# A change to a kernel

A Trainium2 kernel in Tile for eight cores. Each change is traced through the code before it is run; then its result is given, and at the end why.

## The inputs

From the reference program:

~~~python
D_MODEL = 1024
BATCH = 1
SEQ = 512
DEPTH = 2
GRID_W = 64
CTX_LEN = 256
EPS = 1e-6
D_BRANCH = D_MODEL // 2
N_BRANCH = 3
HEAD_DIM = 64
ATT_HEADS = D_BRANCH // HEAD_DIM
ATT_KV_HEADS = ATT_HEADS // 4
WINDOW = 128
ATT_BLOCK = 128
ROPE_BASE = 10000.0
HG_DK = 128
HG_HEADS = D_BRANCH // HG_DK
HG_DV = D_BRANCH // HG_HEADS
HG_CHUNK = 64
MLP_CHUNK = 128
MLP_GROUP_DIM = 128
MLP_GROUPS = D_BRANCH // MLP_GROUP_DIM
D_FF = -(-8 * D_MODEL // (3 * 256)) * 256
IN_SPLITS = (ATT_HEADS * HEAD_DIM, ATT_KV_HEADS * HEAD_DIM, ATT_KV_HEADS * HEAD_DIM,
             D_BRANCH, D_BRANCH, D_BRANCH, D_BRANCH, D_BRANCH,
             D_BRANCH, D_BRANCH, N_BRANCH * D_MODEL)
D_IN = sum(IN_SPLITS)
kernel_name = "hybrid_gated_parallel_dit_block"
_drawn_inputs = setup_float32
def setup_float32(seed: int = 0) -> dict:
    key = jax.random.key(0)
    ks = jax.random.split(key, 24)
    nrm = lambda k, shape, s: jax.random.normal(k, shape, jnp.float32) * s
    D = D_MODEL
    return {
        'x': nrm(ks[0], (BATCH, SEQ, D), 1.0),
        'c': nrm(ks[1], (BATCH, D), 1.0),
        'ctx': nrm(ks[2], (BATCH, CTX_LEN, D), 1.0),
        'c_ctx': nrm(ks[3], (D,), 1.0),
        'w_ada': nrm(ks[4], (DEPTH, D, 6 * D), 0.5 * D ** -0.5),
        'b_ada': nrm(ks[5], (DEPTH, 6 * D), 0.02),
        'norm1_g': 1.0 + nrm(ks[6], (DEPTH, D), 0.02),
        'norm2_g': 1.0 + nrm(ks[7], (DEPTH, D), 0.02),
        'w_in': nrm(ks[8], (DEPTH, D, D_IN), D ** -0.5),
        'attn_sink': nrm(ks[9], (DEPTH, ATT_HEADS), 1.0),
        'hg_lb_logits': nrm(ks[10], (DEPTH, 2, D_BRANCH), 1.0),
        'hg_norm_g': 1.0 + nrm(ks[11], (DEPTH, D_BRANCH), 0.02),
        'mlp_v_norm_g': 1.0 + nrm(ks[12], (DEPTH, D_BRANCH), 0.02),
        'mlp_v_norm_b': nrm(ks[13], (DEPTH, D_BRANCH), 0.02),
        'mlp_ws': nrm(ks[14], (DEPTH, MLP_GROUPS, MLP_CHUNK, MLP_CHUNK), MLP_CHUNK ** -0.5),
        'mlp_bs': 1.0 + nrm(ks[15], (DEPTH, MLP_GROUPS, MLP_CHUNK), 0.02),
        'w_branch': nrm(ks[16], (DEPTH, N_BRANCH, D_BRANCH, D), D_BRANCH ** -0.5),
        'w_out': nrm(ks[17], (DEPTH, D, D), D ** -0.5),
        'w_ffn_gate': nrm(ks[18], (DEPTH, D, D_FF), D ** -0.5),
        'w_ffn_up': nrm(ks[19], (DEPTH, D, D_FF), D ** -0.5),
        'w_ffn_down': nrm(ks[20], (DEPTH, D_FF, D), D_FF ** -0.5),
        'final_norm_g': 1.0 + nrm(ks[21], (D,), 0.02),
    }
def setup_float32(seed=0):
    import zlib
    import numpy as np
    out = dict(_drawn_inputs(seed))
    spreads = {}
    factors = {'ctx': 3.551,
     'norm1_g': 5.764,
     'norm2_g': 6.793,
     'attn_sink': 8.0,
     'hg_lb_logits': 8.0,
     'hg_norm_g': 8.0,
     'mlp_v_norm_g': 8.0,
     'mlp_v_norm_b': 8.0,
     'mlp_bs': 8.0,
     'final_norm_g': 2.743}
    for name, (base, spread) in spreads.items():
        noise = np.random.default_rng([zlib.crc32(name.encode()), seed]).standard_normal(out[name].shape)
        drawn = base * np.exp(spread * noise) if base else spread * noise
        out[name] = __import__('jax').numpy.asarray(drawn.astype(out[name].dtype))
    for name, factor in factors.items():
        out[name] = (out[name] * factor).astype(out[name].dtype)
    return out
def setup_inputs():
    return {k: jnp.asarray(v).astype(jnp.bfloat16) for k, v in setup_float32(0).items()}
~~~

## The kernel

This version passes the check below. Parts that the changes do not touch are left out, as marked.

~~~python
import numpy as np
import ml_dtypes
import concourse.bass as bass
from concourse import mybir
BF = mybir.dt.bfloat16
F32 = mybir.dt.float32
ALU = mybir.AluOpType
ACT = mybir.ActivationFunctionType
AX = mybir.AxisListType
G8 = [list(range(8))]
ALL = ("core_a", "core_b", "hbm")
EPS = 1e-6
# ... lines 13 to 26 left out
def _consts():
    i = np.arange(128)
    I, Pp = i[:, None], i[None, :]
    lev, msk = [], []
# ... lines 31 to 49 left out
        lev.append(np.concatenate(blocks, axis=1))
        msk.append(np.concatenate(masks, axis=1))
    lev = np.stack(lev).astype(ml_dtypes.bfloat16)
# ... lines 53 to 82 left out
    return lev, msk, misc, cs
def kernel(tc, ins, outs):
# ... lines 85 to 97 left out
    with st:
        P1 = st.enter_context(tc.sbuf_pool(name="p1", bufs=1))
# ... lines 100 to 102 left out
        def bank(name, tag, dt=F32):
            return PS.tile([128, 512 if dt == F32 else 1024], dt, name=name, tag=tag, bufs=2)
        def bank2(name):
            return PS.tile([128, 2, 512], F32, name=name, tag="sp", bufs=1)
        def t1(shape, dt, name, **kw):
            return P1.tile(shape, dt, name=name, tag=name, **kw)
        def bc(ap, axis, shape):
            return ap.unsqueeze(axis).to_broadcast(shape)
        def hold(dma, on):
            if on is not None:
                tc.add_manual_dep(dma.ins, on.ins.name, mybir.DependencyInfo(mybir.DependencyClass.Sync, mybir.DependencyReason.DATA),
                                  reason="exchange first")
        mm = nc.tensor.matmul
        V = nc.vector
        A_ = nc.scalar
# ... lines 118 to 121 left out
        set_ln()
        xrow = P1.tile([96, 1024], BF, name="xrow", tag="g_d")
        nc.sync.dma_start(out=xrow[0:64, :], in_=ins["x"][0])
        nc.sync.dma_start(out=xrow[64:96, :], in_=ins["ctx"][0])
        vrow = t1([34, 128], BF, "vrow")
# ... lines 127 to 136 stand in the diff
        ADA = {"a": (0, 0, 2, "wbc", 16), "b": (0, 2048, 4, "SC", 66), "c": (1, 0, 6, "SA", 70)}
        wada = {}
        def load_ada(key, on=None):
            l, c0, nb, tg, _ = ADA[key]
            w = P1.tile([128, 8, nb * 128], BF, name=f"wada{key}", tag=tg)
            v = ins["w_ada"][l].rearrange("(k p) n -> p k n", p=128)
            hold(nc.sync.dma_start(out=w[:], in_=v[:, :, bass.ds(c0 + pid * (nb * 128), nb * 128)]), on)
            wada[key] = w
        load_ada("a")
        brow = P1.tile([1, 772], BF, name="brow", tag="vn")
# ... lines 147 to 149 left out
        def cols(l, dst, off, n, on=None):
            v = ins["w_in"][l].rearrange("(k p) n -> p k n", p=128)
            hold(nc.sync.dma_start(out=dst, in_=v[:, :, bass.ds(off, n)]), on)
        def load_winR(l, on=None):
            wr = P1.tile([128, 8, 384], BF, name=f"winR{l}", tag="winR")
            cols(l, wr[:, :, 256:384], 1280 + d_dir * 512 + d_hd * 128, 128, on)
            cols(l, wr[:, :, 128:256], 2304 + d_hd * 128, 128, on)
            wR[l] = wr
            if l == 1:
                load_winV(l, on)
        def load_winV(l, on=None):
            cols(l, wR[l][:, :, 64:128], 3840 + pid * 64, 64, on)
            cols(l, wR[l][:, :, 0:64], 640 + d_kv * 64, 64, on)
        def load_winA(l, on=None):
            wt = P1.tile([128, 8, 384], BF, name=f"winA{l}", tag="winA")
            cols(l, wt[:, :, 128:256], 768 + d_hd * 128, 128, on)
            if l == 0:
                load_winV(l, on)
            cols(l, wt[:, :, 0:64], pid * 64, 64, on)
            cols(l, wt[:, :, 64:128], 512 + d_kv * 64, 64, on)
            cols(l, wt[:, :, 256:320], 2816 + pid * 64, 64, on)
            cols(l, wt[:, :, 320:384], 3328 + pid * 64, 64, on)
            wA[l] = wt
        def load_winG(l, on=None):
# ... lines 174 to 176 left out
        load_winR(0)
        nc.sync.dma_start(out=wrow[32:36, :], in_=ins["b_ada"][0, bass.ds(2048 + pid * 512, 512)].rearrange("(k p) -> k p", p=128))
        nc.sync.dma_start(out=wrow[36:42, :], in_=ins["b_ada"][1, bass.ds(pid * 768, 768)].rearrange("(k p) -> k p", p=128))
        nc.sync.dma_start(out=wrow[0:16, :], in_=ins["norm2_g"][:].rearrange("l (k p) -> (l k) p", p=128))
        nc.sync.dma_start(out=wrow[16:24, :], in_=ins["hg_norm_g"][:].rearrange("l (k p) -> (l k) p", p=128))
        nc.sync.dma_start(out=wrow[24:32, :], in_=ins["final_norm_g"][:].rearrange("(k p) -> k p", p=128))
        bo = 0
        for (key, n) in (("mlp_bs", 128), ("mlp_v_norm_g", 64), ("mlp_v_norm_b", 64), ("hg_lb_logits", 128), ("attn_sink", 1)):
            for l in range(2):
                src_ = ins[key][l, 0] if key in ("mlp_bs", "hg_lb_logits") else ins[key][l]
# ... lines 187 to 189 left out
        for l in range(2):
            nc.sync.dma_start(out=wsr[:, l, :], in_=ins["mlp_ws"][l, 0])
        wbr = [[None] * 3, [None] * 3]
# ... lines 193 to 215 left out
        def load_wd(l, i, on):
            v = ins["w_ffn_down"][l].rearrange("(r x) n -> x r n", r=8)
            M = 128 if i < 2 else 96
# ... lines 219 to 236 left out
        for h in range(2):
            pt = bank(f"xt{h}", "b1", BF)
# ... lines 239 to 262 left out
        def ada(key):
            l, c0, nb, _, bo_ = ADA[key]
            ps = bank(f"ada{key}", "pt")
            for i in range(nb):
                for k in range(8):
                    mm(ps[:, 2 * i:2 * i + 2], wada[key][:, k, i * 128:(i + 1) * 128], scT[:, k, :], start=(k == 0), stop=(k == 7))
            mine = P1.tile([128, 2 * nb], F32, name=f"adam{key}", tag=f"adam{key}")
            V.tensor_tensor(mine[:].rearrange("p (i w) -> p i w", w=2), ps[:, 0:2 * nb].rearrange("p (i w) -> p i w", w=2),
                            bc(vv(bo_, nb), 2, [128, nb, 2]), ALU.add)
            allv = P1.tile([128, 8, 2 * nb], F32, name=f"adaa{key}", tag=f"adaa{key}")
            collect([([(allv[:], mine[:], "ag")], [allv[:]])], "ada")
            adav[key] = allv[:].rearrange("p r (i w) -> p (r i) w", w=2).rearrange("p (v j) w -> p v j w", j=8)
# ... lines 275 to 280 left out
        def ada_2(key):
# ... lines 282 to 285 left out
            V.scalar_tensor_tensor(A2[:], v[:, o + 2], 1.0, bc(n2g[l], 2, [128, 8, 2]), ALU.add, ALU.mult)
# ... lines 287 to 290 left out
        def warm(n):
            pz = bank("pz", "b1")
            for _ in range(n):
                mm(pz[:], ident, lev[:, 0:512], start=True, stop=True)
        def warm0(n):
            pz = bank("pz", "b1")
            for _ in range(n):
                mm(pz[:, 0:384], ident, misc[:, 256:640], start=True, stop=True)
# ... lines 299 to 305 left out
        def norm_rs(w):
            lo, hi, _ = SEG[w]
            n = hi - lo
            ps = bank("nps", "b1")
            for k in range(8):
                mm(ps[:, 0:n], onesD[:], sqt[w][:, k, :], start=(k == 0), stop=(k == 7))
# ... lines 312 to 314 left out
        def norm_xa(w, A):
# ... lines 316 to 318 left out
            V.tensor_tensor(xa[:], xT[:, :, lo:hi], bc(A[:, :, w], 2, [128, 8, n]), ALU.mult)
# ... lines 320 to 326 left out
        def norm_send(w, xa, B):
# ... lines 328 to 330 left out
            for a in range(0, 8, kn):
                V.tensor_tensor(xa[:, a:a + kn], xa[:, a:a + kn], bc(rst[w][:], 1, [128, kn, n]), ALU.mult)
                V.tensor_tensor(hs[:, a:a + kn], xa[:, a:a + kn], bc(B[:, a:a + kn, w], 2, [128, kn, n]), ALU.add)
# ... lines 334 to 337 left out
        for w in range(2):
            lo, hi, _ = SEG[w]
            n = hi - lo
            norm_rs(w)
            hs = P1.tile([128, 8, n], BF, name=f"hs{w}", tag=f"hs{w}")
# ... lines 343 to 348 stand in the diff
        def vv(off, n):
            return vT[:, off:off + n]
        n1g = [vv(18, 8), vv(26, 8)]
        n2g = [vv(34, 8), vv(42, 8)]
        fng = vv(58, 8)
        cth = t1([128, 16], F32, "cth")
        A_.activation(cth[:], vv(0, 16), ACT.Exp, scale=-1.0)
        V.tensor_scalar(cth[:], cth[:], UMAX, 1.0, ALU.min, ALU.add)
        V.reciprocal(cth[:], cth[:])
# ... lines 358 to 366 stand in the diff
        hgh = t1([128, 2, 4], F32, "hgh")
        def late_vectors():
            pv = bank("pv", "pt", BF)
            nc.tensor.transpose(pv[:, 0:42], wrow[:], ident[0:42, 0:42])
            V.tensor_copy(vT[:, 34:76], pv[:, 0:42])
            V.tensor_scalar(hgh[:].rearrange("p l h -> p (l h)"), vv(50, 8), 0.5, None, ALU.mult)
        hT = [hx0, hc0]
        first = None
        def modulate(w, k, eng):
            h_ = hT[w]
            a_, b_ = adaS[0]["A1"][:, k, w:w + 1], adaS[0]["B1"][:, k, w:w + 1]
            if eng == "v":
                return V.tensor_scalar(h_[:, k, :], h_[:, k, :], a_, b_, ALU.mult, ALU.add)
            return A_.activation(h_[:, k, :], h_[:, k, :], ACT.Identity, scale=a_, bias=b_)
# ... lines 381 to 386 left out
        def row_consts():
            for (o, n) in ((0, 512), (512, 256)):
                pb = bank("pbc", "b1")
                mm(pb[:, 0:n], ones1[:], brow[0:1, o:o + n], start=True, stop=True)
                V.tensor_copy(bcs[:, o:o + n], pb[:, 0:n])
        bsb = [bcs[:, 0:128], bcs[:, 128:256]]
        vgb = [bcs[:, 256:320], bcs[:, 320:384]]
        vbb = [bcs[:, 384:448], bcs[:, 448:512]]
        lbl = [bcs[:, 512:640], bcs[:, 640:768]]
        load_winA(0, first)
        lev = t1([128, 1153], BF, "lev")
        hold(nc.sync.dma_start(out=lev[:], in_=lev_d[bass.ds(d_dir, 1)].rearrange("a p n -> p (a n)")), first)
# ... lines 399 to 409 left out
        def lower_bound():
            V.tensor_tensor(lbd[:], lbl[0], lbl[1], ALU.subtract)
            A_.activation(lbd[:], lbd[:], ACT.Exp)
            V.tensor_scalar(lbd[:], lbd[:], UMAX, 1.0, ALU.min, ALU.add)
            V.reciprocal(lbv[:], lbd[:])
            V.tensor_scalar(olb[:], lbv[:], -1.0, 1.0, ALU.mult, ALU.add)
        vslot = [i + d_dir * (1 - 2 * i) for i in range(2)] + [2 + i + d_dir * (3 - 2 * i) for i in range(4)]
        QS = 0.5 * 128 ** -0.5
        def layer(l, hx, hc):
            need = l == 0
            S = adaS[l]
            W = 96 if need else 64
            LO = 0 if need else 2
            wr, wa = wR[l], wA[l]
            segs = SEG if need else SEG[:1]
# ... lines 425 to 428 left out
            kr = P1.tile([128, 6, 128], BF, name="kr", tag="kr")
            nhi = P1.tile([128, 6, 128], BF, name="nhi", tag="nhi")
            mark = {}
            def lhs(tt, k):
                return hc[:, k, 128 * tt:128 * tt + 128] if tt < 2 else hx[:, k, 128 * (tt - 2):128 * (tt - 1)]
            def rowp(tt, tag):
                ps = bank("rowp", tag)
                for t in (tt, tt + 1):
                    o = (t - tt) * 256
                    for k in range(8):
                        i_ = mm(ps[:, o:o + 256], lhs(t, k), wr[:, k, 128:384], start=(k == 0), stop=(k == 7))
                        mark.setdefault("first", i_)
                        if tt < 2:
                            mark.setdefault("ctx", i_)
                pv_ = ps[:].rearrange("p (t n) -> p t n", t=2)
                A_.activation(u[:, tt:tt + 2, :], pv_[:, :, 128:256], ACT.Exp, scale=-1.0)
                V.tensor_copy(rv[:, tt:tt + 2, 128:256], pv_[:, :, 0:128])
            def rowv(a, b, tag):
                ps = bank("rowv", tag)
                for t in range(a, b):
                    o = (t - a) * 128
                    for k in range(8):
                        mm(ps[:, o:o + 128], lhs(t, k), wr[:, k, 0:128], start=(k == 0), stop=(k == 7))
                return lambda: A_.copy(rv[:, a:b, 0:128], ps[:, 0:(b - a) * 128].rearrange("p (t n) -> p t n", n=128))
            def fgate(a, b):
# ... lines 454 to 456 left out
                if l == 1:
                    lu = P1.tile([128, 4, 128], F32, name="lu", tag="scr3", bufs=2)
                    V.tensor_tensor(lu[:, 0:n], u[:, a:b], bc(lbv[:], 1, [128, n, 128]), ALU.mult)
                A_.activation(e1[:, a:b], nl[:, a:b], ACT.Exp, scale=-1.0)
                if l == 1:
                    A_.activation(lu[:, 0:n], lu[:, 0:n], ACT.Ln, bias=1.0)
                    V.tensor_tensor(nl[:, a:b], nl[:, a:b], lu[:, 0:n], ALU.subtract)
                    V.tensor_tensor(e1[:, a:b], e1[:, a:b], bc(olb[:], 1, [128, n, 128]), ALU.mult)
                V.tensor_copy(nhi[:, a:b], nl[:, a:b])
                V.tensor_tensor(kr[:, a:b], u[:, a:b], e1[:, a:b], ALU.mult)
            def projx(w_, ct, tag):
                px = bank("px", tag) if isinstance(tag, str) else tag
                for k in range(8):
                    mm(px[:], w_[:, k, ct * 128:(ct + 1) * 128], hx[:, k, :], start=(k == 0), stop=(k == 7))
                return px
            def projc(w_, ct, tag):
                pc = bank("pc", tag) if isinstance(tag, str) else tag
                for k in range(8):
                    mm(pc[:, 0:256], w_[:, k, ct * 128:(ct + 1) * 128], hc[:, k, :], start=(k == 0), stop=(k == 7))
                return pc
            rowp(2, "pa")
            if need:
# ... lines 479 to 482 left out
            rowp(4, "pt")
            fgate(2, 6)
            rowp(0, "pa")
            qT = P1.tile([128, 768], BF, name="qT", tag="qT")
            tq = P1.tile([128, 768], F32, name="tq", tag="scr3", bufs=2)
            qp = bank2("qp")
            projx(wa, 1, qp[:, 0, :])
            ev_va = rowv(2, 6, "pt")
            if need:
# ... lines 492 to 497 stand in the diff
            def qtanh(a, b, h):
                A_.activation(tq[:, a:b], qp[:, h, 0:b - a], ACT.Tanh, scale=0.5)
            def qmul(a, b, h):
                V.scalar_tensor_tensor(qT[:, a:b], tq[:, a:b], 1.0, qp[:, h, 0:b - a], ALU.add, ALU.mult)
            qtanh(256, 768, 0)
            if need:
# ... lines 504 to 506 left out
            if not need:
                load_br(1, mark["ctx"])
                load_winG(1, mark["ctx"])
            stt = P1.tile([128, 12], F32, name="stt", tag="stt")
            sv = stt[:].rearrange("p (t w) -> p t w", w=2)
            cvv = rv[:, :, 64:128]
            sqf = P1.tile([128, 6, 64], F32, name="sqf", tag="scr3", bufs=2)
            A_.activation(sqf[:], cvv, ACT.Square)
            sta = P1.tile([128, 8, 12], F32, name="sta", tag="sta")
            px = projx(wa, 0, "pa")
            xc = P1.tile([128, 512], BF, name="xc", tag="xc")
# ... lines 518 to 529 stand in the diff
                for tt in range(a, b):
                    nc.tensor.transpose(pk[:, (tt - a) * 128:(tt - a + 1) * 128], kr[:, tt, :], ident)
                A_.copy(kT[:, a * 128:b * 128], pk[:, 0:(b - a) * 128])
# ... lines 533 to 560 stand in the diff
            g_src = P1.tile([128, 8, 3, W], BF, name=f"g_src{W}", tag="g_src")
            g_d = P1.tile([128, 8, 3, W], BF, name=f"g_d{W}", tag="g_d")
            o_d = P1.tile([128, 8, W], BF, name=f"o_d{W}", tag="o_d")
            ag_d = P1.tile([128, 9, 2, W], BF, name=f"ag_d{W}", tag="ag_d")
            c_d = P1.tile([128, 9, W], BF, name=f"c_d{W}", tag="c_d")
# ... lines 566 to 570 left out
            GP = nc.gpsimd
            def states():
                for (a, b) in ((2, 6), (0, 2)):
                    kvp = bank("kvp", "pt")
                    for tt in range(a, b):
                        mm(kvp[:, (tt - a) * 128:(tt - a + 1) * 128], ke[:, tt, :], rv[:, tt, 128:256], start=True, stop=True)
                    A_.copy(kvs[:, a:b, :], kvp[:, 0:(b - a) * 128].rearrange("p (t n) -> p t n", n=128))
            def states_rec():
                for i in range(6):
# ... lines 580 to 582 left out
                    if need or i >= 2:
                        GP.tensor_copy(Sin[:, bass.ds(ci, 1), :].rearrange("p a n -> p (a n)"), Sst[:, i, :])
                    if i < 5:
                        V.scalar_tensor_tensor(Sst[:, i + 1, :], Sst[:, i, :], Dt[:, bass.ds(ci, 1)],
                                               kvs[:, bass.ds(ci, 1), :].rearrange("p a n -> p (a n)"), ALU.mult, ALU.add)
            def f_bgcu(c):
                ps = projc(wa, 2, "b1") if c else projx(wa, 2, "b1")
                n, t0, lo, hi = (256, 0, 64, 96) if c else (512, 256, 0, 64)
                A_.copy(cuT[:, t0:t0 + n], ps[:, 0:n])
                A_.activation(tb[:, t0:t0 + n], ps[0:64, 0:n], ACT.Tanh, scale=0.5)
                GP.tensor_tensor(tb[:, t0:t0 + n], tb[:, t0:t0 + n], cuT[0:64, t0:t0 + n], ALU.mult)
                GP.tensor_tensor(ag_src[:, :, 1, lo:hi], tb[:, t0:t0 + n].rearrange("p (s w) -> p s w", s=8),
                                 cuT[0:64, t0:t0 + n].rearrange("p (s w) -> p s w", s=8), ALU.add)
            def f_gate(b, c):
                ps = projc(wG[l], b, "b1") if c else projx(wG[l], b, "b1")
                n, lo, hi = (256, 64, 96) if c else (512, 0, 64)
                A_.activation(g_src[:, :, b, lo:hi], ps[:, 0:n].rearrange("p (s w) -> p s w", s=8), ACT.Tanh, scale=0.5)
            def mlp_norm():
                sm = P1.tile([128, 6, 2], F32, name="sm", tag="sm")
                V.tensor_reduce(sm[:].rearrange("p t w -> p (t w)"), sta[:].rearrange("p r f -> p f r"), AX.X, ALU.add)
                V.tensor_scalar(sm[:], sm[:], 1.0 / 512, None, ALU.mult)
                var = P1.tile([128, 6], F32, name="var", tag="var")
                V.tensor_tensor(var[:], sm[:, :, 0], sm[:, :, 0], ALU.mult)
                V.tensor_tensor(var[:], sm[:, :, 1], var[:], ALU.subtract)
                V.tensor_scalar(var[:], var[:], 0.0, EPS, ALU.max, ALU.add)
                nc.gpsimd.tensor_tensor(var[:], var[:], nhalf[:].to_broadcast([128, 6]), ALU.pow)
                mark["sm"], mark["var"] = sm, var
# ... lines 610 to 624 stand in the diff
                for (a, b, lo, hi) in ((2, 6, 0, 64), (0, 2, 64, 96)) if need else ((2, 6, 0, 64),):
                    n = b - a
                    pm = bank("pm", "pa")
                    for tt in range(a, b):
                        mm(pm[64:128, (tt - a) * 128:(tt - a + 1) * 128], vnb[:, tt, :], wsT[:], start=True, stop=False)
                        mm(pm[64:128, (tt - a) * 128:(tt - a + 1) * 128], ones1[:, 0:64], bsb[l][0:1], start=False, stop=True)
                    post.append(lambda a=a, b=b, lo=lo, hi=hi, n=n, pm=pm: V.tensor_tensor(
# ... lines 632 to 635 left out
            def hg_args(tt):
# ... lines 637 to 639 left out
                qc = qT[:, tt * 128:(tt + 1) * 128]
                kc = kT[:, tt * 128:(tt + 1) * 128]
                for h in range(2):
                    pa = bank("parg", "pa")
                    mark["args"] = mm(pa[:], nhi[:, tt, :], lev[:, 512 * h:512 * h + 512], start=True, stop=True)
                    A_.activation(E[:, 4 * h:4 * h + 4].rearrange("p a n -> p (a n)"), pa[:], ACT.Exp, scale=-1.0)
                    V.tensor_tensor(EQ[:, 4 * h:4 * h + 4], E[:, 4 * h:4 * h + 4], bc(qc, 1, [128, 4, 128]), ALU.mult)
                    m = 4 - h
                    V.tensor_tensor(EK[:, 4 * h:4 * h + m], E[:, 4 * h:4 * h + m], bc(kc, 1, [128, m, 128]), ALU.mult)
                EQs[tt], EKs[tt] = EQ, EK
            def hg_att(tt):
                EQ, EK = EQs[tt], EKs[tt]
                qc = qT[:, tt * 128:(tt + 1) * 128]
                kc = kT[:, tt * 128:(tt + 1) * 128]
                att = P2.tile([128, 8, 128], BF, name="att", tag="att")
                for h in range(2):
                    pt = bank("patt", "pt")
                    for a in range(4 * h, 4 * h + 4):
                        mm(pt[:, (a % 4) * 128:(a % 4 + 1) * 128], EK[:, a, :] if a < 7 else kc, EQ[:, a, :] if a < 7 else qc,
                           start=True, stop=True)
                    V.tensor_tensor(att[:, 4 * h:4 * h + 4].rearrange("p a n -> p (a n)"), pt[:], msk[:, 512 * h:512 * h + 512], ALU.mult)
                atts[tt] = att
            def hg_out(tt):
                att, EQ = atts[tt], EQs[tt]
                po = bank("po", "b1")
                for a in range(8):
                    mm(po[:, 0:128], rv[:, tt, 128:256], att[:, a, :], start=(a == 0), stop=False)
                mm(po[:, 0:128], Sin[:, tt, :], EQ[:, 7, :], start=False, stop=True)
                d_, s_ = (o_src[:, 4 * tt:4 * tt + 4, 64:96], 4) if tt < 2 else (o_src[:, 2 * (tt - 2):2 * (tt - 2) + 2, 0:64], 2)
                return lambda: A_.activation(d_, po[:, 0:128].rearrange("p (s w) -> p s w", s=s_), ACT.Copy, scale=QS)
            Pms, PTs = {}, {}
            def locs_of(qi):
                j = qi - 2
                return [t for t in (j - 1, j, j + 1) if 0 <= t < 4] if qi >= 2 else []
            def at_score(qi):
                j = qi - 2
                locs = locs_of(qi)
                qa = aq[:, j * 128:(j + 1) * 128] if qi >= 2 else qkc[0:64, qi * 128:(qi + 1) * 128]
                nk = len(locs) + 2
                sp = bank2("sp")
                sf = sp[:].rearrange("p a n -> p (a n)")
                if locs:
# ... lines 682 to 684 left out
                    mm(sf[:, 0:nl_], qa, ak[:, locs[0] * 128:locs[0] * 128 + nl_], start=True, stop=not (ml or mr), skip_group_check=True)
                    if ml:
                        mm(sf[:, 0:128], ident, mleft, start=False, stop=not mr, skip_group_check=True)
                    if mr:
                        mm(sf[:, nl_ - 128:nl_], ident, mright, start=False, stop=True, skip_group_check=True)
                c0 = len(locs) * 128
                for u_ in range(2):
                    mm(sf[:, c0 + 128 * u_:c0 + 128 * u_ + 128], qa, akc[:, 128 * u_:128 * u_ + 128], start=True, stop=True)
                nkk = nk * 128
                mm(sf[:, nkk:nkk + 1], ones1[:], sink8[:, l:l + 1], start=True, stop=True)
                mx = P2.tile([128, 1], F32, name="mx", tag="mx")
                V.tensor_reduce(mx[:], sf[:, 0:nkk + 1], AX.X, ALU.max)
                nb = P2.tile([128, 1], F32, name="nb", tag="nb")
# ... lines 698 to 707 stand in the diff
            def at_tr(qi):
                nk = len(locs_of(qi)) + 2
                pp = bank("pp", "b1", BF)
                for a in range(nk):
                    nc.tensor.transpose(pp[:, a * 128:(a + 1) * 128], Pms[qi][:, a * 128:(a + 1) * 128], ident)
                PT = P2.tile([128, 640], BF, name="PT", tag="PT")
                A_.copy(PT[:, 0:nk * 128], pp[:, 0:nk * 128])
                PTs[qi] = PT
            def at_out(qi):
                j = qi - 2
                tiles = [t + 2 for t in locs_of(qi)] + [0, 1]
                nk = len(tiles)
                po = bank("pao", "b1")
                for a, t in enumerate(tiles):
                    mm(po[0:64, 0:128], rv[:, t, 0:64], PTs[qi][:, a * 128:(a + 1) * 128], start=(a == 0), stop=(a == nk - 1))
                d_, s_ = (ag_src[:, 4 * qi:4 * qi + 4, 0, 64:96], 4) if qi < 2 else (ag_src[:, 2 * j:2 * j + 2, 0, 0:64], 2)
                return lambda: A_.copy(d_, po[0:64, 0:128].rearrange("p (s w) -> p s w", s=s_))
# ... lines 725 to 737 stand in the diff
            pw = bank("pw", "b1", BF)
            nc.tensor.transpose(pw[:, 0:128], wsr[:, l, :], ident)
            wsT = P1.tile([128, 128], BF, name="wsT", tag="wsT")
            V.tensor_copy(wsT[:], pw[:, 0:128])
            if need:
                load_br(0, mark["args"])
                load_brc(0, mark["args"])
                load_wg(0, mark["args"])
            else:
                load_brc(1, mark["args"])
                load_wo(1, mark["args"])
            for i, tt in enumerate(order):
                last = i == len(order) - 1
                if i == 1 and not need:
                    load_wg(1, mark["args"])
                if i == 2:
                    if need:
# ... lines 755 to 764 stand in the diff
                    at_score(order[i + 1])
# ... lines 766 to 794 stand in the diff
                    ada_2("b")
            warm(4)
            collect([
                ([(g_d[:].rearrange("p r b w -> p r (b w)"), g_src[:].rearrange("p r b w -> p r (b w)"), "a2a")], [g_d[:]]),
                ([(ag_d[0:64, 1:9].rearrange("p r b w -> p r (b w)"), ag_src[:].rearrange("p r b w -> p r (b w)"), "a2a"),
# ... lines 800 to 804 left out
            os_ = P1.tile([128, 4, W], F32, name=f"os{W}", tag="kr")
# ... lines 806 to 812 left out
            def ro_pre(w):
                lo, hi, _ = SEG[w]
                n = hi - lo
                V.tensor_tensor(bgh[:, :, lo:hi], ag_d[:].rearrange("p r b w -> p r b w")[:, 1:9:2, 1, lo:hi],
                                bc(hgh[:, l, :], 2, [128, 4, n]), ALU.mult)
            def ro_sum(w):
                lo, hi, _ = SEG[w]
                V.tensor_tensor(os_[:, :, lo:hi], odv[:, :, 0, lo:hi], odv[:, :, 1, lo:hi], ALU.add)
                V.tensor_tensor(osq[:, :, lo:hi], os_[:, :, lo:hi], os_[:, :, lo:hi], ALU.mult)
                V.tensor_tensor(os_[:, :, lo:hi], os_[:, :, lo:hi], bgh[:, :, lo:hi], ALU.mult)
            def ro_rs(w):
                lo, hi, _ = SEG[w]
                n = hi - lo
                ph = bank("ph", "b1")
                phv = ph[:, 0:4 * n].rearrange("p (h w) -> p h w", h=4)
                for h in range(4):
                    mm(phv[:, h], onesH[:], osq[:, h, lo:hi], start=True, stop=True)
                A_.activation(orr[:, :, lo:hi], phv, ACT.Ln, bias=epsT[:])
                A_.activation(orr[:, :, lo:hi], orr[:, :, lo:hi], ACT.Exp, scale=-0.5)
# ... lines 832 to 835 left out
            def mg_ac(w, j0, jn, tag):
                lo, hi, _ = SEG[w]
                n = hi - lo
                if w not in gms:
                    gms[w] = P1.tile([128, 2, 8, n], BF, name=f"gm{w}", tag=("nl", "ke")[w])
                gm = gms[w]
                py = bank("pac", tag)
                pyv = py[:, 0:2 * jn * n].rearrange("p (b j w) -> p b j w", b=2, j=jn)
                for j in range(j0, j0 + jn):
# ... lines 845 to 851 stand in the diff
                    V.tensor_tensor(gm[:, 0, j0:j0 + jn], gm[:, 0, j0:j0 + jn], gm[:, 1, j0:j0 + jn], ALU.add)
                return evac
            def mg_b(w, tags):
                lo, hi, _ = SEG[w]
# ... lines 856 to 858 left out
                for t_, tg in enumerate(tags):
                    a, b = t_ * jn, t_ * jn + jn
                    py = bank("pyb", tg)
                    pyv = py[:, 0:jn * n].rearrange("p (j w) -> p j w", j=jn)
                    for j in range(a, b):
                        for kk in range(4):
                            mm(pyv[:, j - a], wbr[l][1][:, kk, j * 128:(j + 1) * 128], bT[:, kk, lo:hi], start=(kk == 0), stop=(kk == 3))
                    V.scalar_tensor_tensor(gm[:, 1, a:b], gdv[:, 1, a:b, lo:hi], 1.0, pyv, ALU.add, ALU.mult)
                    V.tensor_tensor(mT[:, a:b, lo:hi], gm[:, 0, a:b], gm[:, 1, a:b], ALU.add)
            def resid(w, views, g):
                lo, hi, _ = SEG[w]
                n = hi - lo
                for (j0, jn, pv_) in views:
                    tmp = P1.tile([128, 8, n], F32, name=f"rt{w}", tag="scr3", bufs=2)
                    V.tensor_tensor(tmp[:, j0:j0 + jn], pv_, bc(g[:, j0:j0 + jn, w], 2, [128, jn, n]), ALU.mult)
                    V.tensor_tensor(xT[:, j0:j0 + jn, lo:hi], xT[:, j0:j0 + jn, lo:hi], tmp[:, j0:j0 + jn], ALU.add)
            def outp(w, nk, pick, g, tags, mid=None):
# ... lines 876 to 878 left out
                for t_, tg in enumerate(tags):
                    p1_ = bank("pwo", tg)
                    v_ = p1_[:, 0:jn * n].rearrange("p (j w) -> p j w", j=jn)
                    for j in range(t_ * jn, t_ * jn + jn):
                        for k in range(nk):
                            lw, rh = pick(j, k)
                            mm(v_[:, j - t_ * jn], lw, rh, start=(k == 0), stop=(k == nk - 1))
# ... lines 886 to 888 left out
            def outp_parts(w, parts, pick, g, tags):
                n = SEG[w][1] - SEG[w][0]
                jn = 8 // len(tags)
                vs = [bank("pwo", tg)[:, 0:jn * n].rearrange("p (j w) -> p j w", j=jn) for tg in tags]
                for pi, (a, b) in enumerate(parts):
                    for t_ in range(len(tags)):
                        for j in range(t_ * jn, t_ * jn + jn):
                            for k in range(a, b):
                                lw, rh = pick(j, k)
                                mm(vs[t_][:, j - t_ * jn], lw, rh, start=(pi == 0 and j == t_ * jn and k == a),
                                   stop=(pi == len(parts) - 1 and k == b - 1), skip_group_check=True)
                        if pi == len(parts) - 1:
                            resid(w, [(t_ * jn, jn, vs[t_])], g)
            def wout(w):
# ... lines 903 to 908 stand in the diff
            ro_rs(0)
            ev1 = mg_ac(0, 4, 4, "pt")
            ev0()
            ro_b(0)
            ev2 = mg_ac(1, 0, 8, "pa") if need else None
            ev1()
            if need:
                ro_sum(1)
            mg_b(0, ("pa", "b1"))
            if need:
# ... lines 919 to 923 left out
            if need:
                mg_b(1, ("b1",))
# ... lines 926 to 929 left out
            if need:
# ... lines 931 to 935 left out
            warm(4 if need else 20)
            set_et()
            fds = []
            ffirst = None
            for (lo, hi, w) in segs:
                n = hi - lo
                N = 8 * n
                hsrc = hx2 if w == 0 else hc2
                f_src = P1.tile([128, 8, 3, n], BF, name=f"f_src{w}", tag=("u", "nhi")[w])
                f_d = P1.tile([128, 8, 2, n], BF, name=f"f_d{w}", tag=("e1", "nlo")[w])
                f_e = P1.tile([128, 8, n], BF, name=f"f_e{w}", tag=("os_e0", "os_e1")[w])
                for i in range(3):
                    M = 128 if i < 2 else 96
                    pg = bank("pg", "pa")
                    pu = bank("pu", "pt")
                    for (pp_, gu) in ((pg, 0), (pu, 1)):
                        for k in range(8):
                            i_ = mm(pp_[0:M, 0:N], wg[l][:, k, gu, i * 128:i * 128 + M], hsrc[:, k, :], start=(k == 0), stop=(k == 7))
                            if ffirst is None and (gu == 1 or not need):
# ... lines 955 to 963 stand in the diff
                    V.tensor_tensor(f_src[0:M, :, i, :], th[0:M, 0:N].rearrange("p (s w) -> p s w", s=8),
                                    pu[0:M, 0:N].rearrange("p (s w) -> p s w", s=8), ALU.mult)
                s01 = (f_d[:, :, 0:2, :].rearrange("p r b w -> p r (b w)"), f_src[:, :, 0:2, :].rearrange("p r b w -> p r (b w)"), "a2a")
                s2 = (f_e[0:96], f_src[0:96, :, 2, :], "a2a")
                if need:
# ... lines 969 to 971 left out
                fds.append((f_d, f_e))
                if need and w == 0:
# ... lines 974 to 977 left out
            def down(w, mid=None):
                def pick(j, n):
                    i, r = n // 8, n % 8
                    M = 128 if i < 2 else 96
                    return wd[l][i][0:M, r, j * 128:(j + 1) * 128], (fds[w][0][0:M, r, i, :] if i < 2 else fds[w][1][0:M, r, :])
                outp(w, 24, pick, S["g2"], (("b1", "b1"), ("pa", "pt"))[w], mid) if need else outp_parts(w, ((0, 16), (16, 24)), pick, S["g2"], ("b1", "b1"))
            down(0)
            if not need:
# ... lines 986 to 990 left out
            def mid():
                norm_rs(0)
                res.append(norm_send(0, xa, S1["B1"]))
# ... lines 994 to 1005 left out
        V.tensor_tensor(xa[:], xT[:, :, 0:64], bc(fng, 2, [128, 8, 64]), ALU.mult)
# ... lines 1007 to 1009 left out
        for h in range(2):
            V.tensor_tensor(fo[:, 4 * h:4 * h + 4], xa[:, 4 * h:4 * h + 4], bc(rst[0][:], 1, [128, 4, 64]), ALU.mult)
            pf = bank("pf", "b1", BF)
# ... lines 1013 to 1024 left out
~~~

## The check

Each version is built for the chip and then run in the instruction-level simulator with its race detector on. The run must end, and the outputs must be finite and agree with the reference within bounds. A version can fail by a data race, a semaphore race, a deadlock, NaN or inf, wrong values, a read of memory that it has not written, or a refusal by the build. The simulator fills memory that was never written with NaN and refuses most reads of bytes that still belong to an earlier tile. Tile gives a tile its slot at its first write; tiles of one tag take their slots in the order in which the code first writes them, while other ready work may be reordered; a deadlock over slots is found when the kernel is built.

## Change 1, to the kernel above

~~~diff
--- before.py
+++ after.py
@@ -127,10 +127,10 @@
         wrow = t1([42, 128], BF, "wrow")
         misc = t1([128, 640], BF, "misc")
         A_.dma_start(out=misc[:, 256:640], in_=misc_d[:, 256:640])
-        A_.dma_start(out=vrow[0:8, :], in_=ins["c"][0].rearrange("(k p) -> k p", p=128))
-        A_.dma_start(out=vrow[8:16, :], in_=ins["c_ctx"][:].rearrange("(k p) -> k p", p=128))
+        A_.dma_start(out=vrow[18:34, :], in_=ins["norm1_g"][:].rearrange("l (k p) -> (l k) p", p=128))
         A_.dma_start(out=vrow[16:18, :], in_=ins["b_ada"][0, bass.ds(pid * 256, 256)].rearrange("(k p) -> k p", p=128))
-        A_.dma_start(out=vrow[18:34, :], in_=ins["norm1_g"][:].rearrange("l (k p) -> (l k) p", p=128))
+        nc.sync.dma_start(out=vrow[0:8, :], in_=ins["c"][0].rearrange("(k p) -> k p", p=128))
+        nc.sync.dma_start(out=vrow[8:16, :], in_=ins["c_ctx"][:].rearrange("(k p) -> k p", p=128))
         ident = misc[:, 256:384]
         mleft = misc[:, 384:512]
         mright = misc[:, 512:640]
@@ -343,6 +343,7 @@
             V.tensor_tensor(hs[:], xT[:, :, lo:hi], bc(rst[w][:], 1, [128, 8, n]), ALU.mult)
             hraw.append(hs)
         vT = t1([128, 76], F32, "vT")
+        warm0(2)
         pv = bank("pv", "pt", BF)
         nc.tensor.transpose(pv[:, 0:34], vrow[:], ident[0:34, 0:34])
         V.tensor_copy(vT[:, 0:34], pv[:, 0:34])
@@ -358,9 +359,9 @@
         scT = t1([128, 8, 2], BF, "scT")
         V.tensor_tensor(scT[:].rearrange("p k w -> p w k"), cth[:].rearrange("p (w k) -> p w k", w=2),
                         vv(0, 16).rearrange("p (w k) -> p w k", w=2), ALU.mult)
-        warm0(8)
+        warm0(3)
         ada("a")
-        warm0(13)
+        warm0(9)
         hx0 = gather(0, hraw[0])
         hc0 = gather(1, hraw[1])
         ada_1("a")
@@ -492,6 +493,8 @@
                 projc(wa, 1, qp[:, 1, :])
             ev_vb = rowv(0, 2, "pt")
             if need:
+                row_consts()
+                late_vectors()
                 V.tensor_scalar(sink8[:], brow[0:1, 768:770], 8.0, None, ALU.mult)
             fgate(0, 2)
             set_et()
@@ -518,12 +521,12 @@
             xs = P1.tile([128, 512], BF, name="xs", tag="xs")
             V.tensor_tensor(xc[:], px[:], cs[:, 0:512], ALU.mult)
             V.tensor_tensor(xs[:], px[:], cs[:, 512:1024], ALU.mult)
+            qmul(256, 768, 0)
+            if need:
+                qmul(0, 256, 1)
             V.tensor_reduce(sv[:, :, 0], cvv, AX.X, ALU.add)
             V.tensor_reduce(sv[:, :, 1], sqf[:], AX.X, ALU.add)
             collect([([(sta[:], stt[:], "ag")], [sta[:]])], "stat")
-            qmul(256, 768, 0)
-            if need:
-                qmul(0, 256, 1)
             kT = P1.tile([128, 768], BF, name="kT", tag="kT")
             for (a, b) in ((2, 6), (0, 2)) if need else ((2, 6),):
                 pk = bank("pk", "b1", BF)
@@ -533,28 +536,27 @@
             pc = projc(wa, 0, "pt")
             qkc = P1.tile([128, 256], BF, name="qkc", tag="qkc")
             A_.copy(qkc[:], pc[:, 0:256])
-            pe_ = bank2("pend")
-            mm(pe_[:, 0, :], lev[:, 1024:1152], nhi[:, 2:6, :], start=True, stop=True)
-            mm(pe_[:, 1, 0:256], lev[:, 1024:1152], nhi[:, 0:2, :], start=True, stop=True)
-            for tt in range(6):
-                mm(pe_[:, 1, 256 + tt:257 + tt], nhi[:, tt, :], lev[:, 1152:1153], start=True, stop=True)
-            ke = P1.tile([128, 6, 128], BF, name="ke", tag="ke")
-            A_.activation(ke[:, 2:6, :], pe_[:, 0, :].rearrange("p (t n) -> p t n", t=4), ACT.Exp, scale=-1.0)
-            A_.activation(ke[:, 0:2, :], pe_[:, 1, 0:256].rearrange("p (t n) -> p t n", t=2), ACT.Exp, scale=-1.0)
-            Dt = P1.tile([128, 6], F32, name="Dt", tag="Dt")
-            A_.activation(Dt[:], pe_[:, 1, 256:262], ACT.Exp, scale=-1.0)
-            V.tensor_tensor(ke[:], ke[:], kr[:], ALU.mult)
             aq = P1.tile([64, 512], BF, name="aq", tag="aq")
             ak = P1.tile([64, 512], BF, name="ak", tag="ak")
             akc = P1.tile([64, 256], BF, name="akc", tag="akc")
-            for dst, o, tg in ((aq, 0, "b1"), (ak, 128, "pa")):
+            for dst, o, tg in ((aq, 0, "b1"), (ak, 128, "pt")):
                 pr = bank("pr", tg)
                 mm(pr[0:64, :], misc[:, o:o + 64], xc[:], start=True, stop=False)
                 mm(pr[0:64, :], misc[:, o + 64:o + 128], xs[:], start=False, stop=True)
                 A_.copy(dst[:], pr[0:64, :])
-            pr = bank("pr", "pt")
+            pr = bank("pr", "b1")
             mm(pr[0:64, 0:256], misc[:, 128:192], qkc[:], start=True, stop=True)
             A_.copy(akc[:], pr[0:64, 0:256])
+            pe0, pe1 = bank("pend", "pa"), bank("pend", "pt")
+            mm(pe0[:], lev[:, 1024:1152], nhi[:, 2:6, :], start=True, stop=True)
+            mm(pe1[:, 0:256], lev[:, 1024:1152], nhi[:, 0:2, :], start=True, stop=True)
+            for tt in range(6):
+                mm(pe1[:, 256 + tt:257 + tt], nhi[:, tt, :], lev[:, 1152:1153], start=True, stop=True)
+            ke = P1.tile([128, 6, 128], BF, name="ke", tag="ke")
+            A_.activation(ke[:, 2:6, :], pe0[:].rearrange("p (t n) -> p t n", t=4), ACT.Exp, scale=-1.0)
+            A_.activation(ke[:, 0:2, :], pe1[:, 0:256].rearrange("p (t n) -> p t n", t=2), ACT.Exp, scale=-1.0)
+            Dt = P1.tile([128, 6], F32, name="Dt", tag="Dt")
+            A_.activation(Dt[:], pe1[:, 256:262], ACT.Exp, scale=-1.0)
             ag_src = P1.tile([64, 8, 2, W], BF, name=f"ag_src{W}", tag="ag_src")
             c_src = P1.tile([128, 8, W], BF, name=f"c_src{W}", tag="c_src")
             o_src = P1.tile([128, 8, W], BF, name=f"o_src{W}", tag="o_src")
@@ -610,15 +612,15 @@
             def mlp_norm2():
                 sm, var = mark["sm"], mark["var"]
                 vn = P1.tile([128, 6, 64], F32, name="vn", tag="vn")
-                V.tensor_tensor(vn[:], cvv, bc(sm[:, :, 0], 2, [128, 6, 64]), ALU.subtract)
+                GP.tensor_tensor(vn[:], cvv, bc(sm[:, :, 0], 2, [128, 6, 64]), ALU.subtract)
                 vb = P1.tile([128, 6, 64], BF, name="vb", tag="vb")
-                V.tensor_tensor(vb[:], vn[:], bc(var[:], 2, [128, 6, 64]), ALU.mult)
+                GP.tensor_tensor(vb[:], vn[:], bc(var[:], 2, [128, 6, 64]), ALU.mult)
                 mark["vn"] = vb
             def mlp_norm3():
                 vn = mark["vn"]
-                V.tensor_tensor(vn[:], vn[:], bc(vgb[l], 1, [128, 6, 64]), ALU.mult)
+                GP.tensor_tensor(vn[:], vn[:], bc(vgb[l], 1, [128, 6, 64]), ALU.mult)
                 vnb = P1.tile([128, 6, 64], BF, name="vnb", tag="vnb")
-                V.tensor_tensor(vnb[:], vn[:], bc(vbb[l], 1, [128, 6, 64]), ALU.add)
+                GP.tensor_tensor(vnb[:], vn[:], bc(vbb[l], 1, [128, 6, 64]), ALU.add)
                 mark["vnb"] = vnb
             def mlp_out():
                 vnb = mark["vnb"]
@@ -698,10 +700,12 @@
                 V.tensor_scalar(nb[:], mx[:], -0.125, None, ALU.mult)
                 Pm = P2.tile([128, 642], BF, name="Pm", tag="Pm")
                 den = P2.tile([128, 1], F32, name="den", tag="den")
+                Pms[qi] = (Pm, den, nkk, sf, nb)
+            def at_exp(qi):
+                Pm, den, nkk, sf, nb = Pms[qi]
                 A_.activation(Pm[:, 0:nkk + 1], sf[:, 0:nkk + 1], ACT.Exp, bias=nb[:], scale=0.125, accum_out=den[:])
-                Pms[qi] = (Pm, den, nkk)
             def at_norm(qi):
-                Pm, den, nkk = Pms[qi]
+                Pm, den, nkk = Pms[qi][0:3]
                 V.reciprocal(den[:], den[:])
                 V.tensor_scalar(Pm[:, 0:nkk], Pm[:, 0:nkk], den[:], None, ALU.mult)
                 Pms[qi] = Pm
@@ -725,13 +729,15 @@
             if need:
                 F1 = {0: lambda: f_bgcu(0), 1: lambda: f_gate(0, 0), 2: lambda: f_gate(1, 0), 3: lambda: f_gate(2, 0), 4: lambda: f_gate(0, 1),
                       5: lambda: (f_gate(1, 1), f_gate(2, 1))}
-                F2 = {0: lambda: f_bgcu(1), 1: lambda: (late_vectors(), ada("b"), ada("c"), row_consts())}
+                F2 = {0: lambda: f_bgcu(1), 1: lambda: (ada("b"), ada("c"))}
                 order = (2, 3, 4, 5, 0, 1)
             else:
                 F1 = {0: lambda: f_bgcu(0), 1: lambda: f_gate(0, 0), 2: lambda: f_gate(1, 0), 3: lambda: f_gate(2, 0)}
                 F2 = {}
                 order = (2, 3, 4, 5)
             at_score(order[0])
+            V.tensor_tensor(ke[:], ke[:], kr[:], ALU.mult)
+            at_exp(order[0])
             at_norm(order[0])
             hg_args(order[0])
             states()
@@ -755,10 +761,10 @@
                         load_wo(0, mark["args"])
                     load_wd(l, 0, mark["args"])
                 F1[i]()
+                hg_att(tt)
+                at_tr(tt)
                 if i == 3:
                     mlp_out()
-                hg_att(tt)
-                at_tr(tt)
                 if last:
                     set_ln()
                 else:
@@ -766,29 +772,25 @@
                 for p_ in post:
                     p_()
                 post.clear()
-                if last:
-                    at_out(tt)()
-                    hg_out(tt)()
-                else:
-                    evs = [at_out(tt)]
-                    if i == 1:
-                        evs.append(hg_out(order[0]))
-                        for e_ in evs:
-                            e_()
-                        evs = []
-                    if i > 0:
-                        evs.append(hg_out(tt))
+                at_out(tt)()
+                evs = []
+                if i == 1:
+                    evs.append(hg_out(order[0]))
+                if i > 0:
+                    evs.append(hg_out(tt))
+                if not last:
+                    at_exp(order[i + 1])
+                for e_ in evs:
+                    e_()
+                if not last:
                     at_norm(order[i + 1])
                     hg_args(order[i + 1])
-                    for e_ in evs:
-                        e_()
                 if i == 0:
                     states_rec()
                 if i in F2:
                     F2[i]()
-                if i == 1:
+                if i == 0:
                     mlp_norm()
-                if i == 2:
                     mlp_norm2()
                     mlp_norm3()
                 if need and i == 4:
@@ -845,7 +847,8 @@
                     for b in range(2):
                         for kk in range(4):
                             rhs = (ag_d[:, 2 * kk + 1, 0, lo:hi], c_d[:, 2 * kk + 1, lo:hi])[b]
-                            mm(pyv[:, b, j - j0], wbr[l][2 * b][:, kk, j * 128:(j + 1) * 128], rhs, start=(kk == 0), stop=(kk == 3))
+                            i_ = mm(pyv[:, b, j - j0], wbr[l][2 * b][:, kk, j * 128:(j + 1) * 128], rhs, start=(kk == 0), stop=(kk == 3))
+                            mark.setdefault("pac", i_)
                 def evac():
                     V.scalar_tensor_tensor(gm[:, 0, j0:j0 + jn], gdv[:, 0, j0:j0 + jn, lo:hi], 1.0, pyv[:, 0], ALU.add, ALU.mult)
                     V.scalar_tensor_tensor(gm[:, 1, j0:j0 + jn], gdv[:, 2, j0:j0 + jn, lo:hi], 1.0, pyv[:, 1], ALU.add, ALU.mult)
@@ -903,6 +906,9 @@
                 lo, hi, _ = SEG[w]
                 outp(w, 8, lambda j, k: (wo[l][:, k, j * 128:(j + 1) * 128], mT[:, k, lo:hi]), S["g1"], (("pt", "pt"), ("b1",))[w])
             ev0 = mg_ac(0, 0, 4, "pt")
+            if need:
+                load_winR(1, mark["pac"])
+                load_winA(1, mark["pac"])
             for w in range(len(segs)):
                 ro_pre(w)
             ro_sum(0)
@@ -955,9 +961,6 @@
                                 ffirst = i_
                                 load_wd(l, 1, ffirst)
                                 load_wd(l, 2, ffirst)
-                                if need:
-                                    load_winR(1, ffirst)
-                                    load_winA(1, ffirst)
                     th = P2.tile([128, 512], F32, name="th", tag="E")
                     A_.activation(th[0:M, 0:N], pg[0:M, 0:N], ACT.Tanh, scale=0.5)
                     V.scalar_tensor_tensor(th[0:M, 0:N], th[0:M, 0:N], 1.0, pg[0:M, 0:N], ALU.add, ALU.mult)
~~~

### Trace

1. The hunks in order.
   - Head: `vrow` rows 0:16 move to the sync queue; the ACT queue keeps 16:34.
   - `warm0(2)` is added before `pv` (tag `b1`); two other warm counts shrink.
   - Layer 0: `row_consts()` (`b1`) and `late_vectors()` (`pt`) move from `F2[1]` to just after `ev_vb = rowv(0, 2, "pt")`.
   - `qmul` goes before the two reductions.
   - `pend` leaves `bank2` (tag `sp`) for `pe0` (`pa`) and `pe1` (`pt`), placed after the rope banks; the rope banks change tags.
   - `mlp_norm2/3` go from VectorE to GpSimd.
   - `at_exp` is split from `at_score`; the `ke` product follows `at_score(order[0])`.
   - The loop body is reordered; the MLP norms move to `i == 0`.
   - `load_winR(1)` and `load_winA(1)` move to after the first `mg_ac`, held on `mark["pac"]`.

2. `vrow` coverage. The rows are 0:8, 8:16, 16:18 and 18:34, all 34 as before. The transpose reads `vrow[:]`, and Tile orders it behind all four DMAs whatever their queues. `warm0(2)` reads `ident` and `misc[:, 256:640]`, both inside the first ACT DMA. It writes 384 fp32 columns, 1536 bytes of a 2 KiB bank. Closed.

3. Can `late_vectors()` starve on `pt`, which has two slots? In layer 0, `rowp(4, "pt")` takes one slot and is evacuated at once by an Exp and a copy. `rowv(2, 6, "pt")` takes another, and its evacuation is deferred to `ev_va`. `rowv(0, 2, "pt")` reuses the slot of `rowp(4)`. `pv` is the next `pt` tile, so it needs the release of `rowv(2, 6)`, whose reader is a later ScalarE copy.
   - The cycle needs that copy to depend on `pv`. It reads only its own bank and writes `rv[:, 2:6, 0:128]`.
   - ScalarE work printed before it is `fgate(0, 2)` and `qtanh`. The first reads `u` and gates evacuated from `rowp`, the second reads `qp`. Neither reads `vT`, `hgh` or `bcs`.
   - VectorE parts of `fgate` are independent of the `vT` copy, and ready work may pass it.
   - No other `pt` tile is written between. The call of `ev_va` itself lies among left-out lines; it stands after this point, and nothing printed ties it to `pv`.
   So TensorE's transpose waits for a ScalarE copy that does not wait for it. No cycle appears.

4. `row_consts` takes `pbc` twice from `b1`, each copied out straight away. It reads `brow`, whose tag `vn` is shared with the later `vn` tile. Does the earlier MLP norm overwrite `brow` too soon? Reads of `brow` are `row_consts` and the `sink8` scale, both printed before the loop. `vn` is first written at `i == 0`, after both, so its slot waits only on past readers. Leaving `row_consts` in `F2[1]` would have put a `brow` read behind `vn`; the move removes that. `vgb`, `vbb` and `bsb` are slices of `bcs`, written before `mlp_norm3` and `mlp_out` read them. `lower_bound` also reads later, though its call is left out.

5. `late_vectors` fills `vT[:, 34:76]` and `hgh`. `ada("b")` reads from column 66 and `ada("c")` from column 70, both in `F2[1]`, after the write. `hgh` is read by `ro_pre` much later. Closed.

6. `qp` and `sp`. The single `sp` slot now goes `qp`, then the score tile. Readers of `qp` are `qtanh` and `qmul`, all issued before `at_score(order[0])`. The `pend` tile in between is gone, which only drops a wait.

7. `pe0` is [128, 512] fp32, exactly one bank. `pe1` holds columns 0:256 and 256:262. All seven matmuls into `pe1` have `start=True, stop=True` on disjoint columns, so a cleared written-bit harms no open group. The Trainium skill's PSUM page says a first-flag matmul clears bits over the bank and not the data. ScalarE reads come after all writes in the code, and Tile serializes the bank. Rope banks: `aq` on `b1`, `ak` on `pt`, `akc` on `b1`, each copied out at once, so no slot is held over.

8. `ke` is written by two Exps, multiplied in place by `kr` after `at_score(order[0])`, and read by `states()` afterwards. `kr` is replaced only by `os_`, after the loop. The ordering holds.

9. `at_exp`. `Pms[qi]` is a five-tuple; `at_norm` takes `[0:3]` and stores `Pm`; `at_tr` indexes `Pms[qi]` after that.
   - `i = 0`: `at_tr(2)`, `at_score(3)`, `at_out(2)()`, no `hg_out`, `at_exp(3)`, `at_norm(3)`, `hg_args(3)`, then `states_rec`.
   - `i = 1`: `at_out` is evacuated, then `hg_out(2)` and `hg_out(3)` hold both `b1` slots. `at_exp(4)` needs no `b1` slot, and both are then evacuated. `Sin` was written at `i = 0`. `hg_args(4)` comes after the `EQ` readers.
   - `i = 5`: no score or exp; `at_out(1)()` then `hg_out(1)` evacuated.
   `sp` for the next score waits on the previous exp, already issued. With `i > 0` and `i == 1`, every query tile gets one `hg_out`. Layer 1 with four trips behaves alike.

10. `mlp_out` at `i == 3` holds two `pa` banks until `post`; only `at_score`, on `sp`, lies between. `hg_args` asks for `pa` after the `post` reads. No starvation.

11. GpSimd legality. `cvv` is a slice of `rv`, `sm` and `var` are SBUF tiles, and `vgb`/`vbb` are slices of `bcs`, a PSUM copy's destination. No operand is PSUM, which the Trainium skill's PSUM page forbids to GpSimd. The shapes are [128, 6, 64] with zero-step broadcasts. In layer 1 `rowv(0, 2)` still runs, so tiles 0 and 1 are written. The pool-engine page warns that consecutive Pool instructions are no barrier between cores, but here each partition is read by the core that wrote it, and Tile adds the waits.

12. MLP norms at `i == 0`: `sta` comes from the `stat` collective issued before the loop, so GpSimd waits on something already started. `ada("b")`'s collective follows and is not needed by it.

13. Weight loads. `wR[0]` is last read by `rowv`/`rowp`; `wA[0]` by `f_bgcu(1)` at `F2[0]`. Both precede `mg_ac`. `mark["pac"]` is set by the first `mg_ac(0, 0, 4, "pt")` before the loads use it. `load_winV(1)` runs inside `load_winR(1)` after `wR[1]` is set, while `wr` and `wa` in the layer keep old objects. Whether an unprinted tile between shares tag `winR` or `winA` cannot be seen; no printed tile there does.

14. Weighing. No step reached a failure. The riskiest access is the `pv` transpose on `pt` behind a deferred copy; it closes because the `ev_va` copy reads nothing that `late_vectors` makes. The forecast is a pass, with the left-out lines as the residue.

Verdict before the run: it passes the check (chance of passing: 77 in 100).

### Result

The version deadlocked.

~~~text
concourse.bass_interp.DeadlockException: Deadlock detected!
Tile pv_457 (needed by I-458, InstMatmult from kernel.py::371) is waiting for a slot of tag 'pt' of pool 'ps' (bufs=2); all of that tag's slots are held by rowv_393, rowv_434.
If the tiles on a line above must be live at the same time, raise bufs= for their tag or give some of them another tag.
Core 0, ins I-459, InstTensorCopy from kernel.py::372 deadlocked waiting for instruction I-458, InstMatmult from kernel.py::371 to complete in instruction I-459
Core 0, ins I-460, InstTensorScalarPtr from kernel.py::373 deadlocked waiting for instruction I-459, InstTensorCopy from kernel.py::372 to complete in instruction I-460
Core 0, ins I-461, InstTensorScalarPtr from kernel.py::498 deadlocked waiting for instruction I-460, InstTensorScalarPtr from kernel.py::373 to start in instruction I-461
Core 0, ins I-462, InstTensorScalarPtr from kernel.py::456 deadlocked waiting for instruction I-461, InstTensorScalarPtr from kernel.py::498 to start in instruction I-462
Core 0, ins I-463, InstActivation from kernel.py::457 deadlocked waiting for instruction I-462, InstTensorScalarPtr from kernel.py::456 to complete in instruction I-463
Core 0, ins I-464, InstActivation from kernel.py::461 deadlocked waiting for instruction I-463, InstActivation from kernel.py::457 to complete in instruction I-464
Core 0, ins I-465, InstTensorCopy from kernel.py::466 deadlocked waiting for instruction I-463, InstActivation from kernel.py::457 to complete in instruction I-465
Core 0, ins I-465, InstTensorCopy from kernel.py::466 deadlocked waiting for instruction I-462, InstTensorScalarPtr from kernel.py::456 to start in instruction I-465
Core 0, ins I-466, InstTensorTensor from kernel.py::467 deadlocked waiting for instruction I-462, InstTensorScalarPtr from kernel.py::456 to complete in instruction I-466
Core 0, ins I-466, InstTensorTensor from kernels/tile_own_142737843
~~~

## Trying a fix

The message says that `pv_457`, needed by I-458 at line 371, waits for a `pt` slot while `rowv_393` and `rowv_434` hold both. In layer 0 these are `rowv(2, 6, "pt")` and `rowv(0, 2, "pt")`, whose ScalarE copies are only returned as lambdas. The change put `late_vectors()` before them. VectorE's copy I-459 waits for I-458, then in order come I-460, the sink scale I-461 and `fgate` I-462; ScalarE's I-463 needs I-462. The deferred copies likely stand behind I-463 among left-out lines, which closes the cycle. The message is cut at I-466. A repair that leaves `pv` on `pt` needs it served while a `pt` slot can still come free. Directly before `rowv(2, 6, "pt")` no deferred bank is held, which rests on no left-out place; `row_consts` uses `b1` and can stay.

~~~diff
--- before.py
+++ after.py
@@ -489,4 +489,6 @@
             qp = bank2("qp")
             projx(wa, 1, qp[:, 0, :])
+            if need:
+                late_vectors()
             ev_va = rowv(2, 6, "pt")
             if need:
@@ -495,5 +497,4 @@
             if need:
                 row_consts()
-                late_vectors()
                 V.tensor_scalar(sink8[:], brow[0:1, 768:770], 8.0, None, ALU.mult)
             fgate(0, 2)
~~~

`pv` now takes a `pt` slot whose earlier readers are already issued, and its VectorE copy frees it before either `rowv` bank is deferred. The peak on `pt` stays at two. `vT[:, 34:76]` and `hgh` are still written before their readers. The remaining risk is a second fault hidden by the first: the layer 1 weight loads now precede `load_wd(l, 1)` and `load_wd(l, 2)`, whose tags are not printed, and the loop was reordered. A pass is likelier than not. Chance of passing: 77 in 100.

The patched version passed the check.

The run confirms that one move is enough: with `late_vectors()` ahead of `rowv(2, 6, "pt")` the deadlock is gone and no second fault shows. It was not run on a chip. The patch cures the fault. It gives up only the chosen place: `pv` and its copies now come before both `rowv` calls. "which rests on no left-out place" is too strong, since four lines after `rowp(2, "pa")` are left out. No printed place shows the same slip.

## Why change 1 failed

The rule that decides, borne out by the message: a tile's first write waits for a free slot of its tag, and on the engine whose copy waits for that write, instructions ordered behind the copy wait too, even when they are independent. A slot whose only reader comes behind them then never comes free. The message shows the holders of both slots and the chain down to ScalarE's I-463 and I-464; that the `rowv` copies stand behind these is inferred, since their calls are in left-out lines and the message is cut.

Before the change these lines were safe because `late_vectors()` stood in `F2[1]`, long after the `rowv` copies.

The build stops while the instructions are being ordered, so no program exists and nothing reaches a chip.

The trace in hindsight. Step 3 went wrong, and step 14 repeats it. It named the right bank, tag and deferred copy, then closed with "VectorE parts of `fgate` are independent of the `vT` copy, and ready work may pass it" and "No cycle appears". It tested only data dependences and assumed that reordering would free the queue.

The Trainium skill's TensorE page calls the ScalarE and VectorE queues strict FIFO, so work can pass only if Tile orders it ahead; the check says only that other ready work may be reordered, which is no promise to close a step on. Counting gives three live `pt` tiles for `bufs=2`, with VectorE work printed behind the third.

The link from `fgate`'s VectorE op to its activation is visible only in the message; but two deferred readers against a third tile was a reason not to close the step. The trace named no second fault, and the patched version, which passed, shows nothing against its other steps.

To carry over. When a change writes a new tile of a tag while deferred copies hold all its slots, follow each engine's queue order, not only data dependences, from that write to the copies that would free a slot; do not count on reordering to open it.
